# Two-layer trunk with gated linear attention, neighbourhood attention and RG-LRU

A Trainium2 kernel in Tile, and a series of changes to it. Each change is traced through the code, then its result is given.

The kernel carries nine 128-token tiles through two residual layers: the first joins four bidirectional gated linear-attention heads with neighbourhood attention, and the second is a convolution followed by an RG-LRU recurrence. Projections run on the TensorEngine as three matmuls over high and low F32R halves into PSUM, while Vector, Scalar and GpSimd do the elementwise work and the sync queue moves the data. Working tiles rotate through 20 `slab` slots, 72 `mini` slots and four PSUM tags that fill the eight banks as 3 + 2 + 2 + 1. The Python `agenda` and `tick` interleave each head's steps, from `ew1` to `o_norm`, with later projection units. The instructions are issued in the written order under `tc.manual_schedule()`, and the framework adds the semaphores and slot releases from the tracked tile accesses.

## The inputs

The reference program's inputs, by name, type and shape:

~~~text
x_prompt: float32 [1, 128, 1024]
x_sample: float32 [1, 1024, 1024]
state_hgrn: float32 [1, 1, 2, 4, 128, 128]
cache_na_k: float32 [1, 1, 8, 128, 64]
cache_na_v: float32 [1, 1, 8, 128, 64]
state_rglru: float32 [1, 1, 2, 1024]
c: float32 [1, 1024]
c_ctx: float32 [1024]
norm_gain: float32 [2, 1024]
w_mod: float32 [2, 1024, 3072]
b_mod: float32 [2, 3072]
w_in_even: float32 [1, 1024, 4608]
w_out_even: float32 [1, 1024, 1024]
hgrn_lb_logits: float32 [2, 2, 512]
hgrn_out_gain: float32 [1, 4, 128]
na_rel_bias: float32 [1, 8, 15, 31]
w_in_odd: float32 [1, 1024, 2048]
w_out_odd: float32 [1, 1024, 1024]
conv_w: float32 [1, 4, 1024]
conv_b: float32 [1, 1024]
rg_gate_w: float32 [1, 2, 2, 8, 128, 128]
rg_gate_b: float32 [1, 2, 2, 1024]
rg_lambda: float32 [1, 2, 1024]
final_gain: float32 [1024]
~~~

## The kernel

This version passes the check below.

~~~python
from contextlib import ExitStack
import concourse.bass as bass
import concourse.tile as tile
from concourse import mybir
from concourse._compat import with_exitstack
F32 = mybir.dt.float32
F32R = mybir.dt.float32r
BF = mybir.dt.bfloat16
I32 = mybir.dt.int32
AF = mybir.ActivationFunctionType
OP = mybir.AluOpType
AX = mybir.AxisListType
D = 1024
T = 1152
NCH = 3
CW = 384
EPS = 1e-6
SLAB = 1160
SM = {}
_o = 0
for _n, _w in (("cond", 16), ("ng", 16), ("logit", 16), ("ogain", 4), ("convw", 32), ("convb", 8),
               ("gateb", 32), ("lam", 16), ("s0", 16)):
    SM[_n] = (_o, _o + _w)
    _o += _w
NSM = _o
@with_exitstack
def trunk_kernel(ctx: ExitStack, tc: tile.TileContext, x, wm, bmr, wfe, wv, woe, wfo, woo, rgw, sm, st0,
                 kct, vcd, bias, msk, amask, cst, fg, y_out, ost, ok, ov, orl):
    nc = tc.nc
    const = ctx.enter_context(tc.tile_pool(name="const", bufs=1))
    mp = ctx.enter_context(tc.tile_pool(name="minis", bufs=72))
    sp = ctx.enter_context(tc.tile_pool(name="slabs", bufs=20))
    pp = ctx.enter_context(tc.tile_pool(name="psum", bufs=1, space=bass.MemoryType.PSUM))
    dp = ctx.enter_context(tc.tile_pool(name="scratch", bufs=1, space=bass.MemoryType.DRAM))
    ctx.enter_context(tc.manual_schedule())
    V, A, G, PE = nc.vector, nc.scalar, nc.gpsimd, nc.tensor
    def mini(name, dt=F32):
        return mp.tile([128, CW], dt, name=name, tag="mini")
    def slab(name, shape=(128, T), dt=F32):
        return sp.tile(list(shape), dt, name=name, tag="slab")
    PB = {"mm": 3, "a": 2, "b": 2, "o": 1}
    def psum(tag, shape=(128, 512)):
        return pp.tile(list(shape), F32, name="ps_" + tag, tag=tag, bufs=PB[tag])
    def load(out, in_):
        return nc.sync.dma_start(out=out, in_=in_)
    def store(out, in_):
        return nc.sync.dma_start(out=out, in_=in_)
    smt = const.tile([128, NSM], F32, name="smt")
    load(smt, sm)
    cs = const.tile([128, 256], F32, name="cs")
    load(cs, cst)
    ident, inv128 = cs[:, 0:128], cs[:, 128:256]
    am = const.tile([128, 256], I32, name="am")
    scm = const.tile([128, CW], BF, name="scm")
    epst = const.tile([128, 1], F32, name="epst")
    nhalf = const.tile([128, 1], F32, name="nhalf")
    vbc = const.tile([128, 512], F32, name="vbc")
    condS = const.tile([128, 8, 32], F32, name="condS")
    modA = [const.tile([128, 8, 2], F32, name=f"modA{l}") for l in range(2)]
    modB = [const.tile([128, 8, 2], F32, name=f"modB{l}") for l in range(2)]
    lbt = const.tile([128, 8], F32, name="lbt")
    oml = const.tile([128, 8], F32, name="oml")
    rgc = const.tile([128, 16], F32, name="rgc")
    nrgc = const.tile([128, 16], F32, name="nrgc")
    rgfin = const.tile([128, 16], F32, name="rgfin")
    gate_d = dp.tile([2, 2, 1024], F32, name="gate_d")
    x1_d = dp.tile([9, 128, 1024], F32, name="x1_d")
    def smc(n, i=None, j=None):
        a, b = SM[n]
        if i is None:
            return smt[:, a:b]
        return smt[:, a + i:a + (i + 1 if j is None else j)]
    V.memset(epst, EPS)
    V.memset(nhalf, -0.5)
    V.memset(scm, 1.0)
    V.memset(scm[:, 0:CW:64], 0.0)
    V.memset(condS, 0.0)
    csig = const.tile([128, 16], F32, name="csig")
    A.activation(csig, smc("cond"), AF.Sigmoid)
    V.tensor_tensor(condS[:, :, 0:2], csig.rearrange("p (k c) -> p k c", c=2),
                    smc("cond").rearrange("p (k c) -> p k c", c=2), OP.mult)
    wsrc = []
    for b in range(2):
        for kh in range(2):
            wsrc.append(wv[0, b, kh])
    W_H = []
    order = []
    for h in range(4):
        if h == 2:
            pass
        for n in range(4):
            order.append(h * 4 + n)
    wsrc = [wv[0, 0, 0], wv[0, 0, 1]] + [wfe[i] for i in range(8)] + [wv[0, 1, 0], wv[0, 1, 1]] \
        + [wfe[i] for i in range(8, 16)] + [wv[1, b, kh] for b in range(2) for kh in range(2)] \
        + [wfe[i] for i in range(16, 28)] + [woe[k] for k in range(8)] + [wfo[i] for i in range(16)] \
        + [woo[k] for k in range(8)]
    IVA = (0, 10)
    IH = (2, 6, 12, 16)
    IVB, IP, IWE, IFO, IWO = 20, 24, 36, 44, 60
    raw, split = {}, {}
    wstate = {"l": 0, "s": 0}
    def w_load(upto):
        while wstate["l"] <= min(upto, len(wsrc) - 1):
            i = wstate["l"]
            raw[i] = slab("wraw", (128, 1024))
            s = wsrc[i]
            load(raw[i], s.rearrange("p k n -> p (k n)") if len(s.shape) == 3 else s)
            wstate["l"] += 1
    def do_split(r, name, hi_eng=None, lo_eng=None):
        n = r.shape[1]
        hi = slab(name + "h", (128, n), F32R)
        lo = slab(name + "l", (128, n), F32R)
        (hi_eng or A).activation(hi, r, AF.Copy) if (hi_eng or A) is A else hi_eng.tensor_copy(hi, r)
        (lo_eng or G).tensor_tensor(lo, r, hi.bitcast(F32), OP.subtract)
        return hi, lo
    def w_split(upto, lo_eng=None):
        w_load(upto)
        while wstate["s"] <= min(upto, len(wsrc) - 1):
            i = wstate["s"]
            split[i] = do_split(raw.pop(i), "w", lo_eng=lo_eng)
            wstate["s"] += 1
    def w_get(i, la_load=2, la_split=1):
        w_split(i)
        w_split(i + la_split)
        w_load(i + la_load)
        return split[i]
    rows = {}
    def mod_load(g, ks):
        for k in ks:
            for hf in range(2):
                t = slab("wm", (128, 1024))
                load(t, wm[g, k, :, hf * 1024:(hf + 1) * 1024])
                rows[g, k, hf] = t
    def mod_row(g):
        t = slab("bmrow", (128, 512))
        ap = bass.AP(tensor=bmr.tensor, offset=bmr.offset + g * 2048, ap=[[512, 4], [0, 32], [1, 512]])
        load(t, ap)
        return t
    def mod_mm(g, ps, ks):
        for k in ks:
            for b in range(4):
                PE.matmul(ps[32 * b:32 * b + 32, :], condS[:, k, :],
                          rows[g, k, b // 2][:, (b % 2) * 512:(b % 2 + 1) * 512],
                          start=(k == 0), stop=(k == 7), skip_group_check=True)
    def mod_evac(g, ps, bm):
        R = slab("modR", (128, 512))
        V.tensor_tensor(R, ps, bm, OP.add)
        return R
    def mod_feat(R, tag):
        pt = psum(tag)
        for j in range(4):
            PE.transpose(pt[:, j * 128:(j + 1) * 128], R[:, j * 128:(j + 1) * 128], ident)
        return pt.rearrange("p (j g c) -> p g j c", j=4, c=32)
    def set_B(l, ptv, g0):
        V.tensor_copy(modB[l].rearrange("p (g j) c -> p g j c", g=2), ptv[:, g0:g0 + 2, :, 0:2])
    def set_A(l, ptv, g0):
        gn = smc("ng", 8 * l, 8 * l + 8).rearrange("p (g j) -> p g j", g=2)
        for g in range(2):
            V.scalar_tensor_tensor(modA[l].rearrange("p (g j) c -> p g j c", g=2)[:, g], ptv[:, g0 + g, :, 0:2],
                                   1.0, gn[:, g][:, :, None].to_broadcast([128, 4, 2]), op0=OP.add, op1=OP.mult)
    def gate_rows(l, R, g0):
        for b in range(2):
            store(gate_d[l, :, b * 512:(b + 1) * 512], R[32 * (g0 + b):32 * (g0 + b) + 2, :])
    hT = {}
    def stats(xt, junk=None):
        if junk is None:
            junk = slab("junk", (128, 1024))
        ss = const.tile([128, 4], F32, name="ss", bufs=4)
        A.activation(junk, xt, AF.Square, accum_out=ss[:, 0:1])
        V.tensor_scalar(ss[:, 1:2], ss[:, 0:1], 1.0 / D, EPS, OP.mult, OP.add)
        G.tensor_tensor(ss[:, 2:3], ss[:, 1:2], nhalf, OP.pow)
        return ss[:, 2:3], junk
    def norm_tile(xt, junk=None):
        rs, _ = stats(xt, junk)
        out = []
        for a in (0, 384, 768):
            n = min(384, D - a)
            t = mini("xn")[:, 0:n]
            V.tensor_scalar(t, xt[:, a:a + n], rs, None, OP.mult)
            out.append(t)
        return out
    def to_hT(l, c, k, xn, tag):
        pt = psum(tag)
        for i in range(3):
            PE.transpose(pt[:, i * 128:(i + 1) * 128], xn[i][k // 3][:, (k % 3) * 128:(k % 3 + 1) * 128], ident)
        tmp = mini("htmp")
        segs = [(0, 128, 0), (128, CW, 1)] if c == 0 else [(0, CW, 1)]
        for a, b, cd in segs:
            V.tensor_scalar(tmp[:, a:b], pt[:, a:b], modA[l][:, k, cd:cd + 1], modB[l][:, k, cd:cd + 1],
                            OP.mult, OP.add)
        hi, lo = mini("hTh", F32R), mini("hTl", F32R)
        A.activation(hi, tmp, AF.Copy)
        G.tensor_tensor(lo, tmp, hi.bitcast(F32), OP.subtract)
        hT[k, c] = (hi, lo)
    def unit_f(i, c):
        wh, wl = split[i]
        ps = psum("mm")
        o = ps[:, :CW]
        for k in range(8):
            hh, hl = hT[k, c]
            w1, w2 = wh[:, k * 128:(k + 1) * 128], wl[:, k * 128:(k + 1) * 128]
            PE.matmul(o, w1, hh, start=(k == 0), stop=False)
            PE.matmul(o, w1, hl, start=False, stop=False)
            PE.matmul(o, w2, hh, start=False, stop=(k == 7))
        return o
    def unit_v(i, t):
        ps = psum("mm")
        o = ps[:, :256]
        c, tt = divmod(t, 3)
        for k in range(8):
            hh, hl = hT[k, c]
            hh, hl = hh[:, tt * 128:(tt + 1) * 128], hl[:, tt * 128:(tt + 1) * 128]
            wh, wl = split[i + k // 4]
            w1, w2 = wh[:, (k % 4) * 256:(k % 4 + 1) * 256], wl[:, (k % 4) * 256:(k % 4 + 1) * 256]
            PE.matmul(o, hh, w1, start=(k == 0), stop=False)
            PE.matmul(o, hh, w2, start=False, stop=False)
            PE.matmul(o, hl, w1, start=False, stop=(k == 7))
        return o
    agenda = {}
    clock = {"u": 0}
    def at(u, f, *a):
        agenda.setdefault(u, []).append((f, a))
    def tick():
        u = clock["u"]
        for f, a in agenda.pop(u, []):
            f(*a)
        clock["u"] = u + 1
    load(am, amask)
    w_load(1)
    xs = {}
    for t in range(3):
        xs[t] = slab("xt", (128, 1024))
        load(xs[t], x[t])
    xn0 = [norm_tile(xs.pop(t)) for t in range(3)]
    bm0 = mod_row(0)
    pm = psum("a")
    for k in range(8):
        mod_load(0, [k])
        mod_mm(0, pm, [k])
    R0 = mod_evac(0, pm, bm0)
    ptv = mod_feat(R0, "b")
    set_A(0, ptv, 2)
    set_B(0, ptv, 0)
    lg = smc("logit").rearrange("p (d w h) -> p d w h", d=2, w=2)
    t8 = [const.tile([128, 2, 4], F32, name=f"t8{i}") for i in range(3)]
    V.tensor_tensor(t8[0], lg[:, :, 0], lg[:, :, 1], OP.max)
    V.tensor_tensor(t8[1], lg[:, :, 0], t8[0], OP.subtract)
    V.tensor_tensor(t8[2], lg[:, :, 1], t8[0], OP.subtract)
    A.activation(t8[1], t8[1], AF.Exp)
    A.activation(t8[2], t8[2], AF.Exp)
    V.tensor_tensor(t8[0], t8[1], t8[2], OP.add)
    V.reciprocal(t8[0], t8[0])
    V.tensor_tensor(lbt.rearrange("p (d h) -> p d h", d=2), t8[1], t8[0], OP.mult)
    V.tensor_scalar(oml, lbt, -1.0, 1.0, OP.mult, OP.add)
    sp_t = [const.tile([128, 16], F32, name=f"sp{i}") for i in range(4)]
    lam = smc("lam")
    V.tensor_scalar(sp_t[0], lam, -1.0, None, OP.mult)
    V.tensor_tensor(sp_t[1], lam, sp_t[0], OP.max)
    A.activation(sp_t[1], sp_t[1], AF.Exp, scale=-1.0)
    V.tensor_scalar(sp_t[2], sp_t[1], 2.0, None, OP.add)
    V.reciprocal(sp_t[2], sp_t[2])
    V.tensor_tensor(sp_t[1], sp_t[1], sp_t[2], OP.mult)
    V.tensor_tensor(sp_t[2], sp_t[1], sp_t[1], OP.mult)
    V.memset(sp_t[3], 1.0 / 17)
    for n in (15, 13, 11, 9, 7, 5, 3, 1):
        V.tensor_tensor(sp_t[3], sp_t[3], sp_t[2], OP.mult)
        V.tensor_scalar(sp_t[3], sp_t[3], 1.0 / n, None, OP.add)
    V.tensor_tensor(sp_t[3], sp_t[3], sp_t[1], OP.mult)
    V.tensor_scalar(sp_t[3], sp_t[3], 2.0, None, OP.mult)
    V.tensor_scalar(sp_t[0], sp_t[0], 0.0, None, OP.max)
    V.tensor_tensor(sp_t[3], sp_t[3], sp_t[0], OP.add)
    V.tensor_scalar(rgc, sp_t[3], 8.0, None, OP.mult)
    V.tensor_scalar(nrgc, sp_t[3], -8.0, None, OP.mult)
    for k in range(8):
        to_hT(0, 0, k, xn0, "b")
    for c in (1, 2):
        xn = []
        for t in range(3 * c, 3 * c + 3):
            xt = slab("xt", (128, 1024))
            load(xt, x[t])
            xn.append(norm_tile(xt))
        for k in range(8):
            to_hT(0, c, k, xn, "b")
    va = {}
    yT = {}
    HQ, HS, HK = {}, {}, {}
    def va_block(b):
        i = IVA[b]
        w_get(i + 1, 1, 0)
        for h in (2 * b, 2 * b + 1):
            va[h] = slab("va", (128, 9, 128))
        for t in range(9):
            o = unit_v(i, t)
            if t == 4:
                w_get(i + 1, 2, 1)
            tick()
            A.activation(va[2 * b][:, t, :], o[:, 0:128], AF.Copy)
            A.activation(va[2 * b + 1][:, t, :], o[:, 128:256], AF.Copy)
    S0 = {}
    HC, HA, HT, HP, HAT, HEX, HO = {}, {}, {}, {}, {}, {}, {}
    def ew1(h, d):
        i = d * 4 + h
        s = HS.pop((h, d))
        A.activation(s, s, AF.Ln, scale=oml[:, i:i + 1], bias=lbt[:, i:i + 1])
        for c in range(3):
            sv = s[:, c * CW:(c + 1) * CW]
            if d:
                sv = sv[:, ::-1]
            V.tensor_tensor_scan(sv, scm, sv, 0.0, OP.mult, OP.add)
        anc = const.tile([128, 18], F32, name="anc", bufs=2)
        ex = const.tile([128, 19], F32, name="ex", bufs=3)
        pa, pe = (31, 63) if d == 0 else (32, 0)
        V.tensor_copy(anc, s[:, pa:T:64])
        V.tensor_tensor(ex[:, 0:18], s[:, pe:T:64], anc, OP.subtract)
        if d == 0:
            V.tensor_tensor(ex[:, 0:1], ex[:, 0:1], anc[:, 1:2], OP.add)
            V.tensor_tensor(ex[:, 2:17], ex[:, 2:17], anc[:, 3:18], OP.add)
            V.tensor_copy(ex[:, 18:19], anc[:, 2:3])
        else:
            V.tensor_tensor(ex[:, 1:2], ex[:, 1:2], anc[:, 0:1], OP.add)
            V.tensor_tensor(ex[:, 3:18], ex[:, 3:18], anc[:, 2:17], OP.add)
            V.tensor_copy(ex[:, 18:19], anc[:, 17:18])
        A.activation(ex, ex, AF.Exp)
        HEX[h, d] = ex
        s3 = s.rearrange("p (c t) -> p c t", t=64)
        V.tensor_tensor(s3, s3, anc[:, :, None].to_broadcast([128, 18, 64]), OP.subtract)
        C = slab("eb")
        A.activation(C, s, AF.Exp)
        A.activation(s, s, AF.Exp, scale=-1.0)
        HC[h, d], HA[h, d] = C, s
    def ew2(h, d):
        i = d * 4 + h
        C, a = HC[h, d], HA[h, d]
        for c in range(3):
            z = slice(c * CW, (c + 1) * CW)
            kp = HK[h, d, c]
            V.scalar_tensor_tensor(kp, kp, oml[:, i:i + 1], a[:, z], op0=OP.mult, op1=OP.mult)
            G.tensor_tensor(a[:, z].rearrange("p (c t) -> p c t", t=64), kp.rearrange("p (c t) -> p c t", t=64),
                            HEX[h, d][:, 6 * c:6 * c + 6, None].to_broadcast([128, 6, 64]), OP.mult)
            q = HQ[h, c]
            if d == 0:
                V.tensor_tensor(C[:, z], q, C[:, z], OP.mult)
            else:
                V.tensor_tensor(q, q, C[:, z], OP.mult)
        if d == 1:
            HC.pop((h, 1))
    def qt(h, d, c, r, n=128):
        if d == 0:
            return HC[h, 0][:, c * CW + r * n:c * CW + (r + 1) * n]
        return HQ[h, c][:, r * n:(r + 1) * n]
    def att(h, d):
        t = slab("at", (128, 9, 128))
        HAT[h, d] = t
        for c in range(3):
            pa = psum("a")
            for r in range(3):
                z = slice(r * 128, (r + 1) * 128)
                PE.matmul(pa[:, z], HK[h, d, c][:, z], qt(h, d, c, r), start=True, stop=True)
            V.tensor_tensor(t[:, 3 * c:3 * c + 3, :].bitcast(I32), pa[:, :CW].bitcast(I32).rearrange("p (t s) -> p t s", s=128),
                            am[:, None, 128 * d:128 * d + 128].to_broadcast([128, 3, 128]), OP.bitwise_and)
        for c in range(3):
            HK.pop((h, d, c))
        if d == 1:
            G.tensor_tensor(HAT[h, 0], HAT[h, 0], HAT.pop((h, 1)), OP.add)
    def ktrans(h, d):
        a = HA.pop((h, d))
        kt = slab("kt", (128, 9, 128))
        for t0, n in ((0, 4), (4, 4), (8, 1)):
            pb = psum("b")
            for t in range(n):
                PE.transpose(pb[:, t * 128:(t + 1) * 128], a[:, (t0 + t) * 128:(t0 + t + 1) * 128], ident)
            A.activation(kt[:, t0:t0 + n, :].rearrange("p t d -> p (t d)"), pb[:, :n * 128], AF.Copy)
        HT[h, d] = kt
    def kv_groups(d):
        seq = [0, 1] + list(range(2, 17)) if d == 0 else [1, 0] + list(range(17, 2, -1))
        return [seq[i:i + 8] for i in range(0, len(seq), 8)]
    def kv(h, d, gi):
        if gi == 0:
            HP[h, d] = [slab("pst", (128, 9, 128)) for _ in range(2)]
        P = HP[h, d]
        ex = HEX[h, d]
        def pst(c):
            return P[c // 9][:, c % 9, :]
        s = 1 if d == 0 else -1
        c_first, c_last = (0, 1) if d == 0 else (1, 0)
        l_first = 2 if d == 0 else 17
        if gi == 0:
            A.activation(pst(l_first), S0.pop((h, d)), AF.Copy, scale=ex[:, 18:19])
        grp = kv_groups(d)[gi]
        pk = (psum("a"), psum("b"))
        def kvp_of(n, c):
            return pk[c % 2][:, (n // 2) * 128:(n // 2 + 1) * 128]
        for n, c in enumerate(grp):
            e = c % 2
            PE.matmul(kvp_of(n, c), HT[h, d][64 * e:64 * e + 64, c // 2, :],
                      va[h][64 * e:64 * e + 64, c // 2, :], start=True, stop=True)
        for n, c in enumerate(grp):
            kvp = kvp_of(n, c)
            if c == c_first:
                V.tensor_copy(pst(c_last), kvp)
            elif c == c_last:
                fin = mini("fin")[:, 0:128]
                V.scalar_tensor_tensor(fin, pst(c), ex[:, c:c + 1], kvp, op0=OP.mult, op1=OP.add)
                store(ost[:, d * 4 + h, :], fin)
            else:
                V.scalar_tensor_tensor(pst(c + s), pst(c), ex[:, c:c + 1], kvp, op0=OP.mult, op1=OP.add)
        if gi == 2:
            HT.pop((h, d))
    def o_chunk(h, c):
        if c == 0:
            HO[h] = (slab("o_sb"), slab("o_sq"))
        po = psum("o")
        for r in range(3):
            PE.matmul(po[:, r * 128:(r + 1) * 128], va[h][:, 3 * c + r, :], HAT[h, 0][:, 3 * c + r, :], start=True,
                      stop=False, skip_group_check=True)
            for e in range(2):
                ch = 6 * c + 2 * r + e
                ds_ = [d for d in range(2) if ch != (0, 1)[d]]
                for d in ds_:
                    PE.matmul(po[:, (2 * r + e) * 64:(2 * r + e + 1) * 64], HP[h, d][ch // 9][:, ch % 9, :],
                              qt(h, d, c, 2 * r + e, 64), start=False, stop=(d == ds_[-1]), skip_group_check=True)
        z = slice(c * CW, (c + 1) * CW)
        V.tensor_copy(HO[h][0][:, z], po[:, :CW])
        A.activation(HO[h][1][:, z], po[:, :CW], AF.Square)
        if c == 2:
            for d in range(2):
                HP.pop((h, d))
                HEX.pop((h, d))
            HC.pop((h, 0))
            HAT.pop((h, 0))
            va.pop(h)
            for cc in range(3):
                HQ.pop((h, cc))
    def o_norm(h, c):
        z = slice(c * CW, (c + 1) * CW)
        o, sq = HO[h]
        pm_ = psum("o")
        PE.matmul(pm_[:, :CW], inv128, sq[:, z], start=True, stop=True)
        A.activation(sq[:, z], pm_[:, :CW], AF.Ln, bias=epst)
        A.activation(sq[:, z], sq[:, z], AF.Exp, scale=-0.5)
        V.tensor_tensor(o[:, z], o[:, z], sq[:, z], OP.mult)
        V.scalar_tensor_tensor(yT[h, c], o[:, z], smc("ogain", h), yT[h, c], op0=OP.mult, op1=OP.mult)
        if c == 2:
            HO.pop(h)
    def gate_evac(key, o):
        t = mini("yT")
        A.activation(t, o, AF.Sigmoid)
        V.tensor_tensor(t, o, t, OP.mult)
        yT[key] = t
    def s0_load(h):
        for d in range(2):
            S0[h, d] = mini("st0")[:, 0:128]
            load(S0[h, d], st0[:, d * 4 + h, :])
    def head(h):
        i0 = IH[h]
        U = clock["u"] + 12
        at(U + 3, s0_load, h)
        at(U, ew1, h, 0)
        at(U + 1, ew1, h, 1)
        at(U + 1, ew2, h, 0)
        at(U + 2, ew2, h, 1)
        at(U + 3, att, h, 0)
        at(U + 3, ktrans, h, 0)
        at(U + 4, att, h, 1)
        at(U + 4, ktrans, h, 1)
        for g in range(3):
            at(U + 5 + g, kv, h, 0, g)
            at(U + 7 + g, kv, h, 1, g)
        for c in range(3):
            at(U + 10 + c, o_chunk, h, c)
            at(U + 12 + c, o_norm, h, c)
        for n in range(4):
            w_get(i0 + n)
            if 1 <= n <= 2:
                HS[h, n - 1] = slab("s")
            for c in range(3):
                o = unit_f(i0 + n, c)
                tick()
                if n == 0:
                    HQ[h, c] = mini("q")
                    A.activation(HQ[h, c], o, AF.Copy)
                elif n < 3:
                    A.activation(HS[h, n - 1][:, c * CW:(c + 1) * CW], o, AF.Sigmoid)
                    HK[h, n - 1, c] = mini("kp")
                    A.activation(HK[h, n - 1, c], o, AF.Sigmoid, scale=-1.0)
                else:
                    gate_evac((h, c), o)
            split.pop(i0 + n)
    va_block(0)
    head(0)
    head(1)
    va_block(1)
    head(2)
    head(3)
    vband = {}
    vbt = {}
    BS = (0, 8, 24, 32)
    def vb_unit(b, t):
        o = unit_v(IVB + 2 * b, t)
        tick()
        if t == 0:
            dst = vbc[:, b * 256:(b + 1) * 256]
        else:
            if (t - 1) // 2 not in vbt:
                vbt[(t - 1) // 2] = slab("vbt", (128, 2, 512))
            dst = vbt[(t - 1) // 2][:, (t - 1) % 2, b * 256:(b + 1) * 256]
        A.activation(dst, o, AF.Copy)
    def band_copy(Rg):
        src = vbt.pop(Rg)
        for jp in range(2):
            vband[Rg, jp] = slab("vband", (128, 2, 512))
        for j in range(4):
            for rr in range(4):
                p0 = (rr % 2) * 64 + BS[j]
                nc.sync.dma_start(out=vband[Rg, j // 2][rr * 32:rr * 32 + 32, j % 2, :],
                                  in_=src[p0:p0 + 32, rr // 2, :])
    for b in range(2):
        w_get(IVB + 2 * b + 1, 1, 0)
        for t in range(9):
            vb_unit(b, t)
            if t == 4:
                w_get(IVB + 2 * b + 1, 2, 1)
            if b == 1 and t in (2, 4, 6, 8):
                band_copy(t // 2 - 1)
        split.pop(IVB + 2 * b)
        split.pop(IVB + 2 * b + 1)
    store(ov, vbc)
    mst = {}
    def mod_step(g, k):
        if k == 0:
            mst["ps"] = psum("a")
        mod_mm(g, mst["ps"], [k])
        rows.pop((g, k, 0))
        rows.pop((g, k, 1))
        if k < 7:
            mod_load(g, [k + 1])
        elif g == 1:
            mod_load(2, [0])
        if k == 7:
            R = mod_evac(g, mst["ps"], mod_row(g))
            if g == 1:
                gate_rows(0, R, 0)
                set_B(1, mod_feat(R, "b"), 2)
            else:
                set_A(1, mod_feat(R, "b"), 0)
                gate_rows(1, R, 2)
    aq, ak = {}, {}
    def rows_of(c):
        out, o0, end = [], 128 if c == 0 else 0, CW
        while o0 < end:
            r = (c * CW + o0 - 128) // 64
            n = min(8 - r % 8, (end - o0) // 64)
            out.append((o0, r, n))
            o0 += n * 64
        return out
    def q_evac(dst, o, c):
        if c == 0:
            A.activation(dst[:, 0:128], o[:, 0:128], AF.Copy, scale=-0.125)
        qv = dst[:, 128:T].rearrange("p (h j r c) -> p h r j c", h=2, j=4, r=8)
        for o0, r, n in rows_of(c):
            A.activation(qv[:, r // 8, 8 - r % 8 - n:8 - r % 8][:, ::-1], o[:, o0:o0 + n * 64].rearrange("p (r j c) -> p r j c", r=n, j=4),
                         AF.Copy, scale=-0.125)
    U = clock["u"]
    at(U, mod_load, 1, [0])
    for g in (1, 2):
        for k in range(8):
            at(U + 1 + 8 * (g - 1) + k, mod_step, g, k)
    for p in range(4):
        for n in range(3):
            i = IP + 3 * p + n
            w_get(i, 2 if p < 3 else 0, 1 if i + 1 < IWE else 0)
            if n < 2:
                dst = slab("kq")
                (ak, aq)[n][p] = dst
            for c in range(3):
                o = unit_f(i, c)
                tick()
                z = slice(c * CW, (c + 1) * CW)
                if n == 0:
                    A.activation(dst[:, z], o, AF.Copy)
                elif n == 1:
                    q_evac(dst, o, c)
                else:
                    gate_evac((4 + p, c), o)
            if n == 0:
                store(ok[p], dst[:, 0:128])
            split.pop(i)
    while agenda:
        tick()
    hT.clear()
    kc_t, vc_t = [], []
    for p in range(4):
        t = mini("kc")[:, 0:128]
        load(t, kct[:, p, :])
        kc_t.append(t)
    for b in range(2):
        t = mini("vc")[:, 0:256]
        load(t, vcd[:, b * 256:(b + 1) * 256])
        vc_t.append(t)
    mkt = []
    for v in range(6):
        t = mini("mkt")
        load(t, msk[v])
        mkt.append(t)
    nbm = {}
    def bias_load(h):
        for hf in range(2):
            for j in range(3):
                t = mini("bT")
                s0 = 4 if hf == 0 else 0
                ap = bass.AP(tensor=bias.tensor, offset=bias.offset + h * 35328 + j * 736 + s0 * 32,
                             ap=[[32, 8], [2208, 16], [1, 384]])
                load(t, ap)
                n = mini("nbm")
                G.tensor_tensor(n, mkt[hf * 3 + j], t, OP.subtract)
                nbm[h, hf, j] = n
    items = []
    for p in range(4):
        items += [(p, hf, j) for hf in range(2) for j in range(4)]
        items.append((p, -1, 0))
    JT = (0, 1, 1, 2)
    aS, aP, aPT, aO = {}, {}, {}, {}
    def grid(apx, e):
        return apx[64 * e:64 * e + 64, 128:T].rearrange("p (r c) -> p r c", c=64)
    def a_score(i):
        p, hf, j = items[i]
        P = slab("P", (128, 2, 512))
        nm = const.tile([128, 8], F32, name="nm", bufs=3)
        if hf >= 0:
            S = [psum("mm"), psum("mm")]
            for e in range(2):
                o0 = 128 + hf * 512 + j * 128
                lq = aq[p][64 * e:64 * e + 64, o0:o0 + 128]
                rk = grid(ak[p], e)[:, 4 * hf:4 * hf + 12, BS[j]:BS[j] + 32]
                PE.matmul(S[e][:, 0:384], lq, rk, start=True, stop=True)
                PE.matmul(S[e][:, 384:512], lq, kc_t[p][64 * e:64 * e + 64, :], start=True, stop=True)
            for e in range(2):
                V.tensor_reduce(nm[:, 4 * e:4 * e + 1], S[e][:, 384:512], AX.X, OP.min)
                V.tensor_tensor_reduce(S[e][:, 0:384], S[e][:, 0:384], nbm[2 * p + e, hf, JT[j]], 1.0,
                                       nm[:, 4 * e:4 * e + 1], OP.add, OP.min, nm[:, 4 * e + 1:4 * e + 2])
                A.activation(P[:, e, :], S[e], AF.Exp, scale=-1.0, bias=nm[:, 4 * e + 1:4 * e + 2],
                             accum_out=nm[:, 4 * e + 2:4 * e + 3])
                V.reciprocal(nm[:, 4 * e + 3:4 * e + 4], nm[:, 4 * e + 2:4 * e + 3])
                V.tensor_scalar(P[:, e, :], P[:, e, :], nm[:, 4 * e + 3:4 * e + 4], None, OP.mult)
        else:
            S = [psum("mm"), psum("mm")]
            for e in range(2):
                PE.matmul(S[e][:, 0:128], aq[p][64 * e:64 * e + 64, 0:128],
                          ak[p][64 * e:64 * e + 64, 0:128], start=True, stop=True)
            for e in range(2):
                s_ = S[e][:, 0:128]
                V.tensor_reduce(nm[:, 4 * e + 1:4 * e + 2], s_, AX.X, OP.min)
                A.activation(P[:, e, 0:128], s_, AF.Exp, scale=-1.0, bias=nm[:, 4 * e + 1:4 * e + 2],
                             accum_out=nm[:, 4 * e + 2:4 * e + 3])
                V.reciprocal(nm[:, 4 * e + 3:4 * e + 4], nm[:, 4 * e + 2:4 * e + 3])
                V.tensor_scalar(P[:, e, 0:128], P[:, e, 0:128], nm[:, 4 * e + 3:4 * e + 4], None, OP.mult)
            aq.pop(p)
            ak.pop(p)
        aP[i] = P
    def a_trans(i):
        p, hf, j = items[i]
        P = aP.pop(i)
        PT = slab("PT", (128, 2, 512))
        n = 4 if hf >= 0 else 1
        for e in range(2):
            pt = psum("a")
            for a in range(n):
                PE.transpose(pt[:, a * 128:(a + 1) * 128], P[:, e, a * 128:(a + 1) * 128], ident)
            if e == 0:
                A.activation(PT[:, e, :n * 128], pt[:, :n * 128], AF.Copy)
            else:
                V.tensor_copy(PT[:, e, :n * 128], pt[:, :n * 128])
        aPT[i] = PT
    def a_pv(i):
        p, hf, j = items[i]
        PT = aPT.pop(i)
        if hf >= 0:
            if j == 0:
                aO[p, hf] = psum("b")
            o = aO[p, hf][:, j * 128:(j + 1) * 128]
            for a in range(4):
                for e in range(2):
                    cc = slice((2 * p + e) * 64, (2 * p + e) * 64 + 64)
                    lv = vband[a + hf, j // 2][:, j % 2, cc] if a < 3 else vc_t[p // 2][:, ((2 * p + e) % 4) * 64:((2 * p + e) % 4) * 64 + 64]
                    PE.matmul(o[64 * e:64 * e + 64, :], lv, PT[:, e, a * 128:(a + 1) * 128], start=(a == 0),
                              stop=(a == 3), skip_group_check=True)
            if j == 3:
                ov4 = aO.pop((p, hf)).rearrange("p (j r c) -> p j r c", j=4, r=8)
                for c in range(3):
                    for o0, r, n in rows_of(c):
                        if r // 8 == hf:
                            yv = yT[4 + p, c][:, o0:o0 + n * 64].rearrange("p (r j c) -> p j r c", r=n, j=4)
                            V.tensor_tensor(yv, ov4[:, :, 8 - r % 8 - n:8 - r % 8, :][:, :, ::-1], yv, OP.mult)
        else:
            o = psum("b")
            for e in range(2):
                cc = slice((2 * p + e) * 64, (2 * p + e) * 64 + 64)
                PE.matmul(o[64 * e:64 * e + 64, 0:128], vbc[:, cc], PT[:, e, 0:128], start=True, stop=True,
                          skip_group_check=True)
            V.tensor_tensor(yT[4 + p, 0][:, 0:128], o[:, 0:128], yT[4 + p, 0][:, 0:128], OP.mult)
    bias_load(0)
    bias_load(1)
    n_it = len(items)
    for i in range(n_it + 3):
        if 0 <= i - 2 < n_it:
            a_trans(i - 2)
        if i < n_it:
            a_score(i)
            p, hf, j = items[i]
            if hf == 1 and j == 3 and p < 3:
                bias_load(2 * p + 2)
                bias_load(2 * p + 3)
            if hf < 0 and p >= 1:
                w_split(IWE + p - 1)
        if 0 <= i - 3 < n_it:
            a_pv(i - 3)
    vband.clear()
    ysp = {}
    def y_split(c):
        for k in range(8):
            yv = yT.pop((k, c))
            hi, lo = mini("yh", F32R), mini("yl", F32R)
            A.activation(hi, yv, AF.Copy)
            V.tensor_tensor(lo, yv, hi.bitcast(F32), OP.subtract)
            ysp[k, c] = (hi, lo)
    def out_tile(i0, t):
        c, tt = divmod(t, 3)
        z = slice(tt * 128, (tt + 1) * 128)
        ps = [psum("mm"), psum("mm")]
        for k in range(8):
            yh, yl = ysp[k, c]
            wh, wl = split[i0 + k]
            for hf in range(2):
                n = slice(hf * 512, (hf + 1) * 512)
                PE.matmul(ps[hf], yh[:, z], wh[:, n], start=(k == 0), stop=False)
                PE.matmul(ps[hf], yh[:, z], wl[:, n], start=False, stop=False)
                PE.matmul(ps[hf], yl[:, z], wh[:, n], start=False, stop=(k == 7))
        if tt == 2:
            for k in range(8):
                ysp.pop((k, c))
        return ps
    def resid(ps, gt, xt):
        r = slab("res", (128, 1024))
        for hf in range(2):
            n = slice(hf * 512, (hf + 1) * 512)
            V.tensor_tensor(r[:, n], ps[hf], gt[:, n], OP.mult)
        G.tensor_tensor(xt, xt, r, OP.add)
        return r
    def gate_tile(l, cd):
        t = slab("gate", (128, 1024))
        src = gate_d[l, cd]
        load(t, bass.AP(tensor=src.tensor, offset=src.offset, ap=[[0, 128], [1, 1024]]))
        return t
    gt = gate_tile(0, 0)
    w_split(IWE + 7, V)
    y_split(0)
    xn = {}
    for t in range(9):
        xt = slab("xt", (128, 1024))
        load(xt, x[t])
        ps = out_tile(IWE, t)
        r = resid(ps, gt, xt)
        if t == 0:
            gt = gate_tile(0, 1)
        store(x1_d[t], xt)
        xn[t] = norm_tile(xt, r)
        if t == 1:
            y_split(1)
        if t == 5:
            y_split(2)
        if t in (3, 6):
            c = t // 3 - 1
            for k in range(8):
                to_hT(1, c, k, [xn[3 * c + i] for i in range(3)], "b")
    for i in range(8):
        split.pop(IWE + i)
    gt = None
    gw = {}
    def gw_get(h):
        r = slab("gwr", (128, 512))
        load(r, rgw[h].rearrange("p g n -> p (g n)"))
        hl = slab("gwhl", (128, 2, 512), F32R)
        A.activation(hl[:, 0], r, AF.Copy)
        G.tensor_tensor(hl[:, 1], r, hl[:, 0].bitcast(F32), OP.subtract)
        gw[h] = hl
    XP, XC, XS, GR, GI, RH = {}, {}, {}, {}, {}, {}
    def conv(j):
        xp = XP.pop(j)
        acc = slab("acc", (128, 1155))
        xc = slab("xc")
        w = [smc("convw", 4 * j + i) for i in range(4)]
        A.activation(acc, xp[:, 0:1155], AF.Identity, scale=w[0], bias=smc("convb", j))
        for i in (1, 2):
            V.scalar_tensor_tensor(acc, xp[:, i:i + 1155], w[i], acc, op0=OP.mult, op1=OP.add)
        V.scalar_tensor_tensor(xc[:, 0:128], xp[:, 3:131], w[3], acc[:, 0:128], op0=OP.mult, op1=OP.add)
        V.scalar_tensor_tensor(xc[:, 128:T], xp[:, 134:1158], w[3], acc[:, 131:1155], op0=OP.mult, op1=OP.add)
        hi, lo = slab("xch", dt=F32R), slab("xcl", dt=F32R)
        A.activation(hi, xc, AF.Copy)
        V.tensor_tensor(lo, xc, hi.bitcast(F32), OP.subtract)
        XC[j], XS[j] = xc, (hi, lo)
    def gates(j, d):
        hi, lo = XS[j]
        w = gw[j]
        GR[j, d] = slab("gr")
        if d == 0:
            for c in range(3):
                yT[j, c] = mini("yT")
        else:
            GI[j] = slab("gi")
        for c in range(3):
            z = slice(c * CW, (c + 1) * CW)
            for q in range(2):
                g = 2 * d + q
                ps = psum(("a", "b")[q])
                o = ps[:, :CW]
                wh, wl = w[:, 0, g * 128:(g + 1) * 128], w[:, 1, g * 128:(g + 1) * 128]
                PE.matmul(o, wh, hi[:, z], start=True, stop=False)
                PE.matmul(o, wh, lo[:, z], start=False, stop=False)
                PE.matmul(o, wl, hi[:, z], start=False, stop=True)
                dst = GR[j, d][:, z] if q == 0 else yT[j, c] if d == 0 else GI[j][:, z]
                A.activation(dst, o, AF.Sigmoid, bias=smc("gateb", (d * 2 + q) * 8 + j))
        if d == 1:
            XS.pop(j)
            gw.pop(j)
    def rg(j, d):
        r = GR.pop((j, d))
        ci = d * 8 + j
        a = slab("ra")
        t2 = slab("rt")
        A.activation(a, r, AF.Exp, scale=nrgc[:, ci:ci + 1])
        A.activation(r, r, AF.Tanh, scale=rgc[:, ci:ci + 1])
        A.activation(t2, a, AF.Square)
        V.scalar_tensor_tensor(r, t2, 1.0, r, op0=OP.add, op1=OP.mult)
        A.activation(r, r, AF.Sqrt)
        s0c = smc("s0", ci)
        if d == 0:
            for c in range(3):
                z = slice(c * CW, (c + 1) * CW)
                u = yT[j, c]
                G.tensor_tensor(u, u, XC[j][:, z], OP.mult)
                V.tensor_tensor(u, u, r[:, z], OP.mult)
                if c == 0:
                    V.tensor_tensor_scan(u[:, 0:128], a[:, 0:128], u[:, 0:128], 0.0, OP.mult, OP.add)
                    V.tensor_copy(rgfin[:, ci:ci + 1], u[:, 127:128])
                    V.tensor_tensor_scan(u[:, 128:CW], a[:, 128:CW], u[:, 128:CW], s0c, OP.mult, OP.add)
                else:
                    V.tensor_tensor_scan(u, a[:, z], u, yT[j, c - 1][:, CW - 1:CW], OP.mult, OP.add)
        else:
            gi = GI.pop(j)
            G.tensor_tensor(gi, gi, XC.pop(j), OP.mult)
            V.tensor_tensor(gi, gi, r, OP.mult)
            V.tensor_tensor_scan(gi[:, 0:128][:, ::-1], a[:, 0:128][:, ::-1], gi[:, 0:128][:, ::-1], 0.0,
                                 OP.mult, OP.add)
            V.tensor_tensor_scan(gi[:, 128:T][:, ::-1], a[:, 128:T][:, ::-1], gi[:, 128:T][:, ::-1],
                                 s0c, OP.mult, OP.add)
            V.tensor_copy(rgfin[:, ci:ci + 1], gi[:, 0:1])
            for c in range(3):
                V.tensor_tensor(yT[j, c], yT[j, c], gi[:, c * CW:(c + 1) * CW], OP.add)
    clock["u"] = 0
    agenda.clear()
    def xb_unit(j, c):
        if j not in XP:
            XP[j] = slab("xp", (128, SLAB))
            V.memset(XP[j][:, 0:2], 0.0)
            V.memset(XP[j][:, 130:133], 0.0)
            V.memset(XP[j][:, 1157:1158], 0.0)
        o = unit_f(IFO + j, c)
        tick()
        if c == 0:
            A.activation(XP[j][:, 2:130], o[:, 0:128], AF.Copy)
            A.activation(XP[j][:, 133:389], o[:, 128:CW], AF.Copy)
        else:
            A.activation(XP[j][:, 5 + c * CW:5 + (c + 1) * CW], o, AF.Copy)
    w_get(IFO, 2, 1)
    units = []
    for j in range(8):
        units += [(j, 0), (j, 1), (j, 2)]
    units = [(0, 0), (0, 1), (1, 0), (1, 1), (0, 2), (1, 2)] + units[6:]
    for j in range(8):
        b = 3 * j + (3 if j else 5)
        if j == 1:
            b = 6
        at(b, gw_get, j)
        at(b + 1, conv, j)
        at(b + 3, gates, j, 0)
        at(b + 4, rg, j, 0)
        at(b + 4, gates, j, 1)
        at(b + 5, rg, j, 1)
    first = True
    for (j, c) in units:
        w_get(IFO + j, 2, 1)
        if (j, c) == (0, 2):
            pass
        xb_unit(j, c)
        if (j, c) == (0, 0):
            for k in range(8):
                to_hT(1, 2, k, [xn[6 + i] for i in range(3)], "b")
            xn.clear()
        if c == 2:
            split.pop(IFO + j, None)
    for j in range(8):
        w_get(IFO + 8 + j, 2, 1)
        for c in range(3):
            o = unit_f(IFO + 8 + j, c)
            tick()
            sg = slab("sg", (128, CW))
            A.activation(sg, o, AF.Sigmoid)
            V.tensor_tensor(sg, o, sg, OP.mult)
            at(max(clock["u"] + 1, 3 * j + 16), lambda jj, cc, s: V.tensor_tensor(yT[jj, cc], yT[jj, cc], s, OP.mult), j, c, sg)
        split.pop(IFO + 8 + j)
    while agenda:
        tick()
    store(orl, rgfin)
    gt = gate_tile(1, 0)
    fgt = slab("fg", (128, 1024))
    load(fgt, bass.AP(tensor=fg.tensor, offset=fg.offset, ap=[[0, 128], [1, 1024]]))
    hT.clear()
    w_split(IWO + 7, V)
    y_split(0)
    for t in range(9):
        xt = slab("xt", (128, 1024))
        load(xt, x1_d[t])
        ps = out_tile(IWO, t)
        r = resid(ps, gt, xt)
        if t == 0:
            gt = gate_tile(1, 1)
        rs, _ = stats(xt, r)
        V.scalar_tensor_tensor(xt, xt, rs, fgt, op0=OP.mult, op1=OP.mult)
        store(y_out[t], xt)
        if t % 3 == 1 and t < 7:
            y_split(t // 3 + 1)
_OUTS = [((9, 128, 1024), "float32"), ((128, 8, 128), "float32"), ((4, 128, 128), "float32"),
         ((128, 512), "float32"), ((128, 16), "float32")]
def _lay_out(i):
    import numpy as np
    def fm(a):
        n = a.shape[-1] // 128
        a = a.reshape(a.shape[:-1] + (n, 128))
        return np.moveaxis(a, -1, 0)
    o = {}
    o["x"] = np.concatenate([i["x_prompt"].reshape(1, 128, D), i["x_sample"].reshape(8, 128, D)], 0)
    wm = i["w_mod"].reshape(2, 8, 128, 6, 512)
    groups = [[(0, 0), (0, 1), (0, 2), (0, 3)], [(0, 4), (0, 5), (1, 0), (1, 1)], [(1, 2), (1, 3), (1, 4), (1, 5)]]
    o["wm"] = np.stack([np.concatenate([wm[l, :, :, b] for l, b in g], -1) for g in groups], 0)
    bm = i["b_mod"].reshape(2, 6, 512)
    o["bmr"] = np.stack([np.stack([bm[l, b] for l, b in g], 0) for g in groups], 0)
    we = i["w_in_even"][0]
    def blocks(w, n):
        return w.reshape(8, 128, n, 128).transpose(2, 1, 0, 3)
    b = blocks(we, 36)
    idx = []
    for h in range(4):
        idx += [h, 4 + h, 8 + h, 16 + h]
    for p in range(4):
        idx += [24 + p, 20 + p, 32 + p]
    o["wfe"] = b[idx]
    wv = np.stack([we[:, 1536:2048], we[:, 3584:4096]], 0)
    o["wv"] = wv.reshape(2, 2, 4, 128, 2, 256).transpose(0, 4, 1, 3, 2, 5)
    o["woe"] = i["w_out_even"][0].reshape(8, 128, 1024)
    o["wfo"] = blocks(i["w_in_odd"][0], 16)
    o["woo"] = i["w_out_odd"][0].reshape(8, 128, 1024)
    o["rgw"] = i["rg_gate_w"][0].reshape(4, 8, 128, 128).transpose(1, 2, 0, 3)
    sm = {
        "cond": np.stack([fm(i["c_ctx"]), fm(i["c"][0])], -1).reshape(128, 16),
        "ng": fm(i["norm_gain"]).reshape(128, 16),
        "logit": fm(i["hgrn_lb_logits"]).reshape(128, 16),
        "ogain": i["hgrn_out_gain"][0].T,
        "convw": fm(i["conv_w"][0]).transpose(0, 2, 1).reshape(128, 32),
        "convb": fm(i["conv_b"][0]),
        "gateb": fm(i["rg_gate_b"][0]).reshape(128, 32),
        "lam": fm(i["rg_lambda"][0]).reshape(128, 16),
        "s0": fm(i["state_rglru"][0, 0]).reshape(128, 16),
    }
    o["sm"] = np.concatenate([sm[n] for n in SM], 1)
    o["st0"] = i["state_hgrn"][0, 0].reshape(8, 128, 128).transpose(1, 0, 2)
    o["kct"] = i["cache_na_k"][0, 0].reshape(4, 2, 128, 64).transpose(1, 3, 0, 2).reshape(128, 4, 128)
    o["vcd"] = i["cache_na_v"][0, 0].transpose(1, 0, 2).reshape(128, 512)
    rb = i["na_rel_bias"][0]
    S = np.zeros((8, 16, 3, 23, 32), np.float32)
    for c in range(16):
        for j, off in enumerate((15, 7, -1)):
            lo, hi = max(0, c - off), min(32, c - off + 31)
            S[:, c, j, 4:19, lo:hi] = rb[:, :, lo - c + off:hi - c + off]
    o["bias"] = S
    r, c = np.arange(7, -1, -1)[:, None, None, None], np.arange(16)[None, :, None, None]
    kr, kc = np.arange(12)[None, None, :, None], np.arange(32)[None, None, None, :]
    m = np.zeros((6, 8, 16, 12, 32), np.float32)
    for hf in range(2):
        rs = np.clip(r + 8 * hf - 4, 0, 8) - 4 * hf
        for j, (c0, b0) in enumerate(((0, 0), (16, 8), (48, 32))):
            cs_ = np.clip(c + c0 - 8, 0, 48) - b0
            okm = (kr >= rs) & (kr < rs + 8) & (kc >= cs_) & (kc < cs_ + 16)
            m[hf * 3 + j] = np.where(okm, 0.0, 1e30)
    o["msk"] = m.reshape(6, 128, 384)
    s, t = np.arange(128)[:, None], np.arange(128)[None, :]
    same = s // 64 == t // 64
    o["amask"] = np.concatenate([np.where(same & (t >= s), -1, 0), np.where(same & (t <= s), -1, 0)], 1).astype(np.int32)
    o["cst"] = np.concatenate([np.eye(128), np.full((128, 128), 1.0 / 128)], 1).astype(np.float32)
    o["fg"] = i["final_gain"].reshape(1, D)
    return o
_INS = ["x", "wm", "bmr", "wfe", "wv", "woe", "wfo", "woo", "rgw", "sm", "st0", "kct", "vcd", "bias", "msk", "amask",
        "cst", "fg"]
def kernel(**inputs):
    import numpy as np
    import concourse.bacc as _bacc
    import concourse.tile as _tile
    from concourse import mybir as _mybir
    from concourse.bass_utils import run_bass_kernel_spmd as _run
    laid = _lay_out({k: np.asarray(v) for k, v in inputs.items()})
    nc = _bacc.Bacc("TRN2", target_bir_lowering=False, num_devices=1)
    arrays, args = {}, []
    for n in _INS:
        a = np.ascontiguousarray(laid[n])
        arrays[f"in_{n}_dram"] = a
        args.append(nc.dram_tensor(f"in_{n}_dram", a.shape, _mybir.dt.from_np(a.dtype), kind="ExternalInput").ap())
    for k, (shape, dtype) in enumerate(_OUTS):
        args.append(nc.dram_tensor(f"out_{k}_dram", shape, _mybir.dt.from_np(np.dtype(dtype)),
                                   kind="ExternalOutput").ap())
    with _tile.TileContext(nc) as tc:
        trunk_kernel(tc, *args)
    r = _run(nc, [arrays], core_ids=[0])
    y, st, kk, vv, rg = (np.asarray(r.results[0][f"out_{k}_dram"]) for k in range(5))
    return (np.ascontiguousarray(y[0:1]), np.ascontiguousarray(y[1:].reshape(1, 1024, D)),
            np.ascontiguousarray(st.transpose(1, 0, 2)).reshape(1, 1, 2, 4, 128, 128),
            np.ascontiguousarray(kk.reshape(8, 64, 128).transpose(0, 2, 1)).reshape(1, 1, 8, 128, 64),
            np.ascontiguousarray(vv.reshape(128, 8, 64).transpose(1, 0, 2)).reshape(1, 1, 8, 128, 64),
            np.ascontiguousarray(rg.reshape(128, 2, 8).transpose(1, 2, 0)).reshape(1, 1, 2, 1024))
~~~

## The check

Each version is built for the chip and then run in the instruction-level simulator with its race detector on. The run must end, and the outputs must be finite and agree with the reference within bounds. A version can fail by a data race (a PSUM bank conflict among them), a semaphore race, a deadlock, NaN or inf, wrong values, a read of memory that it has not written, or a refusal by the build. The simulator fills memory that was never written with NaN and refuses most reads of bytes that still belong to an earlier tile. Tile gives a tile its slot at its first write; tiles of one tag take their slots in the order in which the code first writes them, while other ready work may be reordered; a deadlock over slots is found when the kernel is built.

## Change 1, to the kernel above

~~~diff
--- before.py
+++ after.py
@@ -50,7 +50,7 @@
     cs = const.tile([128, 256], F32, name="cs")
     load(cs, cst)
     ident, inv128 = cs[:, 0:128], cs[:, 128:256]
-    am = const.tile([128, 256], I32, name="am")
+    am = const.tile([128, 128], I32, name="am")
     scm = const.tile([128, CW], BF, name="scm")
     epst = const.tile([128, 1], F32, name="epst")
     nhalf = const.tile([128, 1], F32, name="nhalf")
@@ -344,24 +344,29 @@
                 V.tensor_tensor(q, q, C[:, z], OP.mult)
         if d == 1:
             HC.pop((h, 1))
-    def qt(h, d, c, r, n=128):
+    def qt(h, d, ch):
         if d == 0:
-            return HC[h, 0][:, c * CW + r * n:c * CW + (r + 1) * n]
-        return HQ[h, c][:, r * n:(r + 1) * n]
+            return HC[h, 0][:, ch * 64:(ch + 1) * 64]
+        c, r = divmod(ch, 6)
+        return HQ[h, c][:, r * 64:(r + 1) * 64]
     def att(h, d):
-        t = slab("at", (128, 9, 128))
-        HAT[h, d] = t
-        for c in range(3):
+        if d == 0:
+            HAT[h] = slab("at", (128, 2, 9, 64))
+        for t0, n in ((0, 5), (5, 4)):
             pa = psum("a")
-            for r in range(3):
-                z = slice(r * 128, (r + 1) * 128)
-                PE.matmul(pa[:, z], HK[h, d, c][:, z], qt(h, d, c, r), start=True, stop=True)
-            V.tensor_tensor(t[:, 3 * c:3 * c + 3, :].bitcast(I32), pa[:, :CW].bitcast(I32).rearrange("p (t s) -> p t s", s=128),
-                            am[:, None, 128 * d:128 * d + 128].to_broadcast([128, 3, 128]), OP.bitwise_and)
+            p3 = pa[:, :n * 64].rearrange("p (t s) -> p t s", s=64)
+            for t in range(n):
+                for e in range(2):
+                    ch = 2 * (t0 + t) + e
+                    c, r = divmod(ch, 6)
+                    PE.matmul(p3[64 * e:64 * e + 64, t, :], HK[h, d, c][:, r * 64:(r + 1) * 64], qt(h, d, ch),
+                              start=True, stop=True)
+            V.tensor_tensor(HAT[h][:, d, t0:t0 + n, :].bitcast(I32), p3.bitcast(I32),
+                            am[:, None, 64 * d:64 * d + 64].to_broadcast([128, n, 64]), OP.bitwise_and)
         for c in range(3):
             HK.pop((h, d, c))
         if d == 1:
-            G.tensor_tensor(HAT[h, 0], HAT[h, 0], HAT.pop((h, 1)), OP.add)
+            V.tensor_tensor(HAT[h][:, 0], HAT[h][:, 0], HAT[h][:, 1], OP.add)
     def ktrans(h, d):
         a = HA.pop((h, d))
         kt = slab("kt", (128, 9, 128))
@@ -410,15 +415,15 @@
         if c == 0:
             HO[h] = (slab("o_sb"), slab("o_sq"))
         po = psum("o")
-        for r in range(3):
-            PE.matmul(po[:, r * 128:(r + 1) * 128], va[h][:, 3 * c + r, :], HAT[h, 0][:, 3 * c + r, :], start=True,
-                      stop=False, skip_group_check=True)
-            for e in range(2):
-                ch = 6 * c + 2 * r + e
-                ds_ = [d for d in range(2) if ch != (0, 1)[d]]
-                for d in ds_:
-                    PE.matmul(po[:, (2 * r + e) * 64:(2 * r + e + 1) * 64], HP[h, d][ch // 9][:, ch % 9, :],
-                              qt(h, d, c, 2 * r + e, 64), start=False, stop=(d == ds_[-1]), skip_group_check=True)
+        for r in range(6):
+            ch = 6 * c + r
+            t, e = divmod(ch, 2)
+            dst = po[:, r * 64:(r + 1) * 64]
+            ds_ = [d for d in range(2) if ch != (0, 1)[d]]
+            PE.matmul(dst, va[h][64 * e:64 * e + 64, t, :], HAT[h][64 * e:64 * e + 64, 0, t, :], start=True,
+                      stop=False)
+            for d in ds_:
+                PE.matmul(dst, HP[h, d][ch // 9][:, ch % 9, :], qt(h, d, ch), start=False, stop=(d == ds_[-1]))
         z = slice(c * CW, (c + 1) * CW)
         V.tensor_copy(HO[h][0][:, z], po[:, :CW])
         A.activation(HO[h][1][:, z], po[:, :CW], AF.Square)
@@ -427,7 +432,7 @@
                 HP.pop((h, d))
                 HEX.pop((h, d))
             HC.pop((h, 0))
-            HAT.pop((h, 0))
+            HAT.pop(h)
             va.pop(h)
             for cc in range(3):
                 HQ.pop((h, cc))
@@ -992,9 +997,8 @@
             okm = (kr >= rs) & (kr < rs + 8) & (kc >= cs_) & (kc < cs_ + 16)
             m[hf * 3 + j] = np.where(okm, 0.0, 1e30)
     o["msk"] = m.reshape(6, 128, 384)
-    s, t = np.arange(128)[:, None], np.arange(128)[None, :]
-    same = s // 64 == t // 64
-    o["amask"] = np.concatenate([np.where(same & (t >= s), -1, 0), np.where(same & (t <= s), -1, 0)], 1).astype(np.int32)
+    s, t = np.arange(128)[:, None] % 64, np.arange(64)[None, :]
+    o["amask"] = np.concatenate([np.where(t >= s, -1, 0), np.where(t <= s, -1, 0)], 1).astype(np.int32)
     o["cst"] = np.concatenate([np.eye(128), np.full((128, 128), 1.0 / 128)], 1).astype(np.float32)
     o["fg"] = i["final_gain"].reshape(1, D)
     return o
~~~

The change computes only same-chunk 64-by-64 score blocks, stacked by partition half in one `HAT[h]` slab with a narrower `amask`, and accumulates `o_chunk` per 64 columns. Two things are to be checked: whether scores, mask and `va[h]` rows agree on chunk and partition half, and whether each `start=True` matmul into `po` leaves the sums of the other 64-column groups intact.

In `att`, chunk `ch = 2 * (t0 + t) + e` writes `p3[64 * e:64 * e + 64, t, :]`, so partition 64e + s is key s of that chunk and the 64 columns are its queries. The new `amask` repeats its rule for s modulo 64, and `va[h][64 * e:64 * e + 64, t, :]` holds the same chunk's values. Chunk and half agree.

In `o_chunk`, each 64-column group ends before the next `start=True`, and a start clears written bits, not data, so finished sums would survive it. The start matmul, however, now contracts over 64 partitions: `va[h]` rows 0 to 63 for r = 0 and rows 64 to 127 for r = 1. Both write all 128 partitions of the one `po` bank.

The page "PSUM — Partial Sum Buffer" of the Trainium skill says that different row tiles cannot access one bank at the same time and that software must synchronize them. Between the two stands only chunk 0's `ds_` matmul, on the same queue and with no semaphore wait on the first start matmul. The two writes to `po` are unordered, which is a data race.

Verdict: it fails with a data race.

Result: the version failed with a data race.

~~~text
PsumBankConflict: PSUM bank conflict (core 0): PE WRITE(ps_o_1765) and the earlier PE WRITE(ps_o_1765) both use PSUM bank 7, partitions 0-31, and nothing orders them: the earlier instruction is PE instruction #965 and engine PE is only synchronized with PE instructions through #882. PSUM collision: two Tensor Engine matmuls from different row tiles (stationary operands at SBUF partitions 0 and 64, tiling mode 64x128) write the same PSUM bank quadrant (partitions 0-127 and 0-127) without ordering. The PE array runs different row tiles of one tiling mode concurrently; on trn2 this is NRT error 1004 (PSUM_COLLISION) at 4 or more fp32 columns per matmul and silently wrong sums at 1-2 columns. Order the two with a semaphore wait, or put them on different banks. (neuron-cc's scheduler fences such pairs, in a pass concourse does not run; Tile serializes the accesses to each PSUM bank.)
[cut]
~~~

## Change 2, to the kernel above

~~~diff
--- before.py
+++ after.py
@@ -351,12 +351,17 @@
     def att(h, d):
         t = slab("at", (128, 9, 128))
         HAT[h, d] = t
+        f, a = d, HA[h, d]
         for c in range(3):
             pa = psum("a")
             for r in range(3):
+                o = pa[:, r * 128:(r + 1) * 128]
                 z = slice(r * 128, (r + 1) * 128)
-                PE.matmul(pa[:, z], HK[h, d, c][:, z], qt(h, d, c, r), start=True, stop=True)
-            V.tensor_tensor(t[:, 3 * c:3 * c + 3, :].bitcast(I32), pa[:, :CW].bitcast(I32).rearrange("p (t s) -> p t s", s=128),
+                for e in range(2):
+                    lk = HK[h, d, c][:, z] if e == f else a[:, c * CW + r * 128:c * CW + (r + 1) * 128]
+                    PE.matmul(o[:, e * 64:(e + 1) * 64], lk, qt(h, d, c, 2 * r + e, 64), start=True, stop=True)
+            V.tensor_tensor(t[:, 3 * c:3 * c + 3, :].bitcast(I32),
+                            pa[:, :CW].bitcast(I32).rearrange("p (t s) -> p t s", s=128),
                             am[:, None, 128 * d:128 * d + 128].to_broadcast([128, 3, 128]), OP.bitwise_and)
         for c in range(3):
             HK.pop((h, d, c))
~~~

The change splits each score matmul in `att` into two 64-column halves, taking the stationary operand from `HK` for one half and `HA[h, d]` for the other. Two things are to be checked: whether `HA[h, d]` is written and not yet released when `att` reads it, and whether its columns hold the key scaling needed by the blocks that `am` keeps.

`ew2(h, 0)` is due at U + 1 and `ew2(h, 1)` at U + 2, and both write `HA`. `att(h, 0)` is due at U + 3 and `att(h, 1)` at U + 4. At each of those ticks `ktrans`, which pops `HA[h, d]`, was appended to the agenda after `att`. The tile is therefore written and still held when `att` reads it.

In `ew2`, `kp` becomes the key times `oml` times the inverse decay to the chunk's anchor; this is what `HK` holds and what the query scaling in `qt` cancels. GpSimd then writes `a` as `kp` times `HEX[h, d][:, 6 * c:6 * c + 6, None]`, so `HA` carries an extra per-channel factor, the decay from this chunk's anchor to the next one, or to the chunk's end where a sequence stops, meant for the state update.

`am` keeps only same-chunk blocks. In the half with `e != f`, the kept rows are the keys of chunk 6c + 2r + e, taken from `HA`, so every kept score there is contracted with that extra factor. In each direction every second chunk gets wrong scores, which pass through `o_chunk` and `yT` into both token outputs and on into the second layer's recurrence. The `ost` states come from `ktrans` and are untouched.

Verdict: it gives wrong values.

Result: the version gave wrong values.

~~~text
output 0 (1, 128, 1024): relative error 6.857e-01 (under 2e-2 is asked for); farthest at (0, 22, 253): -60.17369079589844 for 2.546318769454956
output 1 (1, 1024, 1024): relative error 6.384e-01 (under 2e-2 is asked for); farthest at (0, 75, 604): 44.102718353271484 for -36.760047912597656
output 2 (1, 1, 2, 4, 128, 128): relative error 6.064e-06 (under 2e-2 is asked for); farthest at (0, 0, 1, 0, 84, 74): 6.551925182342529 for 6.552055835723877
output 3 (1, 1, 8, 128, 64): relative error 5.661e-07 (under 2e-2 is asked for); farthest at (0, 0, 6, 43, 45): 11.082148551940918 for 11.082162857055664
output 4 (1, 1, 8, 128, 64): relative error 5.679e-07 (under 2e-2 is asked for); farthest at (0, 0, 1, 123, 38): -12.159223556518555 for -12.159210205078125
[cut]
~~~

## Change 3, to the kernel above

~~~diff
--- before.py
+++ after.py
@@ -643,12 +643,12 @@
                 V.reciprocal(nm[:, 4 * e + 3:4 * e + 4], nm[:, 4 * e + 2:4 * e + 3])
                 V.tensor_scalar(P[:, e, :], P[:, e, :], nm[:, 4 * e + 3:4 * e + 4], None, OP.mult)
         else:
-            S = [psum("mm"), psum("mm")]
+            S = psum("mm")
             for e in range(2):
-                PE.matmul(S[e][:, 0:128], aq[p][64 * e:64 * e + 64, 0:128],
+                PE.matmul(S[:, e * 128:(e + 1) * 128], aq[p][64 * e:64 * e + 64, 0:128],
                           ak[p][64 * e:64 * e + 64, 0:128], start=True, stop=True)
             for e in range(2):
-                s_ = S[e][:, 0:128]
+                s_ = S[:, e * 128:(e + 1) * 128]
                 V.tensor_reduce(nm[:, 4 * e + 1:4 * e + 2], s_, AX.X, OP.min)
                 A.activation(P[:, e, 0:128], s_, AF.Exp, scale=-1.0, bias=nm[:, 4 * e + 1:4 * e + 2],
                              accum_out=nm[:, 4 * e + 2:4 * e + 3])
@@ -690,7 +690,7 @@
                     for o0, r, n in rows_of(c):
                         if r // 8 == hf:
                             yv = yT[4 + p, c][:, o0:o0 + n * 64].rearrange("p (r j c) -> p j r c", r=n, j=4)
-                            V.tensor_tensor(yv, ov4[:, :, 8 - r % 8 - n:8 - r % 8, :][:, :, ::-1], yv, OP.mult)
+                            V.tensor_tensor(yv, ov4[:, :, r % 8:r % 8 + n, :], yv, OP.mult)
         else:
             o = psum("b")
             for e in range(2):
~~~

The change puts both heads' context scores into one `S` tile and makes `a_pv` read `ov4` rows in ascending order without the reversal. Two things are to be checked: whether the two matmuls, which read different partition halves, may share one bank of `S`, and whether the rows read from `ov4` follow the order in which `q_evac` lays out the queries.

In the `else` branch of `a_score`, the stationary operand is `aq[p][64 * e:64 * e + 64, 0:128]`: partitions 0 to 63 for e = 0 and 64 to 127 for e = 1. `S` is 512 fp32 wide, exactly one 2 KiB bank. The outputs, columns 0 to 127 and 128 to 255, each cover all 128 partitions. The page "TensorE: Matmul & The Clock Gate" of the Trainium skill describes matmuls on distinct row groups as running concurrently, so queue order does not separate them. Disjoint columns do not help either, since the bank is the shared unit. No wait stands between the two, and the first `V.tensor_reduce` follows the loop. Both writes to `S` are unordered at the first context item, number 8.

`q_evac` stores rows reversed: with r = 0 and n = 4, rows 0 to 3 go to slots 7 down to 4. `ov4[:, :, r % 8:r % 8 + n, :]` reads slots 0 to 3, which hold rows 7 down to 4. This second fault already acts from item 3, but wrong values show only when the outputs are compared; the race stops the version first.

Verdict: it fails with a data race.

Result: the version failed with a data race.

~~~text
PsumBankConflict: PSUM bank conflict (core 0): PE WRITE(ps_mm_5840) and the earlier PE WRITE(ps_mm_5840) both use PSUM bank 6, partitions 0-31, and nothing orders them: the earlier instruction is PE instruction #3653 and engine PE is only synchronized with PE instructions through #3632. PSUM collision: two Tensor Engine matmuls from different row tiles (stationary operands at SBUF partitions 0 and 64, tiling mode 64x128) write the same PSUM bank quadrant (partitions 0-127 and 0-127) without ordering. The PE array runs different row tiles of one tiling mode concurrently; on trn2 this is NRT error 1004 (PSUM_COLLISION) at 4 or more fp32 columns per matmul and silently wrong sums at 1-2 columns. Order the two with a semaphore wait, or put them on different banks. (neuron-cc's scheduler fences such pairs, in a pass concourse does not run; Tile serializes the accesses to each PSUM bank.)
[cut]
~~~

## Change 4, to the kernel above

~~~diff
--- before.py
+++ after.py
@@ -32,7 +32,6 @@
     sp = ctx.enter_context(tc.tile_pool(name="slabs", bufs=20))
     pp = ctx.enter_context(tc.tile_pool(name="psum", bufs=1, space=bass.MemoryType.PSUM))
     dp = ctx.enter_context(tc.tile_pool(name="scratch", bufs=1, space=bass.MemoryType.DRAM))
-    ctx.enter_context(tc.manual_schedule())
     V, A, G, PE = nc.vector, nc.scalar, nc.gpsimd, nc.tensor
     def mini(name, dt=F32):
         return mp.tile([128, CW], dt, name=name, tag="mini")
~~~

The change removes the entry into `tc.manual_schedule()`, so that the instruction order is chosen by the automatic scheduler. Two things are to be checked: whether matmuls that share a bank, such as those into `po`, keep the order their `start` flags need, and whether the slots of `slab`, `mini` and the `psum` tags can always be released under the chosen order.

Every `psum` tile is 512 fp32 wide, one bank, and the tags take 3 + 2 + 2 + 1 = 8 banks. In `o_chunk`, the `start=True` of each `r` clears written bits over the whole bank, so it must not fall among the accumulations of another `r`. All these matmuls write one tensor, `po`, and the framework keeps same-bank accesses within a tensor in traced order, between two matmuls as queue order only; the scheduler receives that as dependencies. Matmuls on different partition halves use separate banks, `pk[c % 2]` and `S[e]`, and a reused slot waits for all accessors of its earlier tile. The order holds.

`slab` has 20 slots and `mini` 72, and within a tag first writes keep code order. Take the earliest unissued instruction in the code: all its producers are issued. If it first-writes a tile, no later tile of that tag holds a slot, and each earlier tile whose accessors all precede it gets released. A slot is then free whenever it is free in the written order, which the printed kernel satisfies. Some instruction can always proceed, so no circle of slot waits closes.

Verdict: it passes the check.

Result: the version passed the check.
